# A change to a kernel

A Trainium2 kernel in raw Bass. Each change is traced through the code before it is run; then its result is given, and at the end why.

## The inputs

From the reference program:

~~~python
D_MODEL = 1024
BATCH = 1
SEQ = 256
DEPTH = 2
CHUNK = 64
N_HEADS = 16
N_KV_HEADS = 4
HEAD_DIM = 64
GROUP = N_HEADS // N_KV_HEADS
ATTN_WIDTH = N_HEADS * HEAD_DIM
KV_WIDTH = N_KV_HEADS * HEAD_DIM
WINDOW = 128
WINDOW_CHUNKS = WINDOW // CHUNK
ROPE_THETA = 10000.0
LRU_WIDTH = D_MODEL
LRU_BLOCKS = 16
LRU_BLOCK_DIM = LRU_WIDTH // LRU_BLOCKS
CONV_WIDTH = 4
LRU_C = 8.0
D_FF = ((8 * D_MODEL // 3 + 255) // 256) * 256
IN_WIDTH = 2 * LRU_WIDTH + ATTN_WIDTH + 2 * KV_WIDTH + 2 * D_MODEL
EPS = 1e-6
NEG_INF = -1e30
kernel_name = "hawk_swa_sink_parallel_hybrid"
_drawn_inputs = setup_inputs
def setup_inputs(seed: int = 0) -> dict:
    key = jax.random.key(seed)
    ks = jax.random.split(key, 24)
    f32 = jnp.float32
    def nrm(k, shape, fan_in):
        return jax.random.normal(k, shape, f32) * (fan_in ** -0.5)
    def gain(k):
        return 1.0 + 0.02 * jax.random.normal(k, (DEPTH, D_MODEL), f32)
    x = jax.random.normal(ks[0], (BATCH, SEQ, D_MODEL), f32)
    start = jax.random.randint(ks[1], (BATCH,), 0, 1024, dtype=jnp.int32) * CHUNK
    positions = start[:, None] + jnp.arange(SEQ, dtype=jnp.int32)[None, :]
    a0 = jax.random.uniform(ks[2], (DEPTH, LRU_WIDTH), f32, 0.9, 0.999)
    u0 = a0 ** (1.0 / LRU_C)
    lru_lambda = jnp.log(u0) - jnp.log1p(-u0)
    return {
        "x": x,
        "positions": positions,
        "pre_mix_g": gain(ks[3]),
        "w_in": nrm(ks[4], (DEPTH, D_MODEL, IN_WIDTH), D_MODEL),
        "conv_w": nrm(ks[5], (DEPTH, CONV_WIDTH, LRU_WIDTH), CONV_WIDTH),
        "conv_b": 0.01 * jax.random.normal(ks[6], (DEPTH, LRU_WIDTH), f32),
        "lru_wa": nrm(ks[7], (DEPTH, LRU_BLOCKS, LRU_BLOCK_DIM, LRU_BLOCK_DIM), LRU_BLOCK_DIM),
        "lru_ba": 0.01 * jax.random.normal(ks[8], (DEPTH, LRU_BLOCKS, LRU_BLOCK_DIM), f32),
        "lru_wx": nrm(ks[9], (DEPTH, LRU_BLOCKS, LRU_BLOCK_DIM, LRU_BLOCK_DIM), LRU_BLOCK_DIM),
        "lru_bx": 0.01 * jax.random.normal(ks[10], (DEPTH, LRU_BLOCKS, LRU_BLOCK_DIM), f32),
        "lru_lambda": lru_lambda,
        "attn_sinks": 0.5 * jax.random.normal(ks[11], (DEPTH, N_HEADS), f32),
        "w_pa": nrm(ks[12], (DEPTH, LRU_WIDTH, D_MODEL), LRU_WIDTH),
        "w_pb": nrm(ks[13], (DEPTH, ATTN_WIDTH, D_MODEL), ATTN_WIDTH),
        "w_o": nrm(ks[14], (DEPTH, D_MODEL, D_MODEL), D_MODEL),
        "post_mix_g": gain(ks[15]),
        "pre_ffn_g": gain(ks[16]),
        "w_ffn_gate": nrm(ks[17], (DEPTH, D_MODEL, D_FF), D_MODEL),
        "w_ffn_up": nrm(ks[18], (DEPTH, D_MODEL, D_FF), D_MODEL),
        "w_ffn_down": nrm(ks[19], (DEPTH, D_FF, D_MODEL), D_FF),
        "post_ffn_g": gain(ks[20]),
    }
def setup_inputs(seed=0):
    import zlib
    import numpy as np
    out = dict(_drawn_inputs(seed))
    spreads = {}
    factors = {'lru_ba': 23.346, 'lru_bx': 8.0, 'attn_sinks': 8.0, 'post_ffn_g': 3.559}
    for name, (base, spread) in spreads.items():
        noise = np.random.default_rng([zlib.crc32(name.encode()), seed]).standard_normal(out[name].shape)
        drawn = base * np.exp(spread * noise) if base else spread * noise
        out[name] = __import__('jax').numpy.asarray(drawn.astype(out[name].dtype))
    for name, factor in factors.items():
        out[name] = (out[name] * factor).astype(out[name].dtype)
    return out
~~~

## The kernel

This version passes the check below. Parts that the changes do not touch are left out, as marked.

~~~python
from contextlib import ExitStack
import numpy as np
import concourse.bass as bass
from concourse import mybir
P = 128
F32 = mybir.dt.float32
F32R = mybir.dt.float32r
I32 = mybir.dt.int32
ALU = mybir.AluOpType
ACT = mybir.ActivationFunctionType
AX = mybir.AxisListType
HEAD_DIM = 64
CHUNK = 64
# ... lines 14 to 19 left out
RAW = 3
RING = 4
PANEL = 2048
class Signal:
    def __init__(self, sem, per_layer, start=0):
        self.sem, self.per_layer, self.start = sem, per_layer, start
    def at(self, layer, n):
        assert 1 <= n <= self.per_layer
        return self.sem, layer * self.per_layer + (self.start + n)
def panel_plan(groups):
    plan = [("kv", 0), ("kv", 1), ("q0", 0), ("q0", 1)]
# ... lines 31 to 44 stand in the diff
    uses = four("xn") + [("u", 0), ("u", 1), ("u", 2), ("gates", 0), ("gates", 1), ("u", 3)]
    uses += [("gates", 2), ("gates", 3)] + [("gates", c) for c in range(4, 8)] + four("gate_a")
    uses += four("gelu") + four("gate_b")
    uses += [("pv", 0), ("pv", 1), ("pa", 0), ("pa", 1), ("pv", 2), ("pv", 3)]
# ... lines 49 to 58 stand in the diff
    _, S, D = x.shape
    DEPTH = w_in.shape[0]
    NT = S // P
    KD = D // P
    GROUPS = w_ffn_gate.shape[2] // 512
    TAIL_COL = 512 * GROUPS
    NH = attn_sinks.shape[1]
    NC = S // CHUNK
    CW = conv_w.shape[1]
    assert (S, D, NT, KD, NH, NC, CW) == (256, 1024, 2, 8, 16, 4, 4)
    assert w_ffn_gate.shape[2] == TAIL_COL + 256
    PLAN = panel_plan(GROUPS)
    NPAN = len(PLAN)
    AT = {name: n for n, name in enumerate(PLAN)}
    COL_U, COL_G, COL_Q, COL_KV, COL_GA, COL_GB = 0, 1024, 2048, 3072, 3584, 4608
    with ExitStack() as ctx:
        def sb(name, shape, dt=F32):
            return ctx.enter_context(nc.sbuf_tensor(name, shape, dt))
        def sem(name):
            return ctx.enter_context(nc.semaphore(name))
        def signal(name, per_layer, start=0):
            return Signal(sem(name), per_layer, start)
        raw = sb("weights_raw", [P, RAW, PANEL])
        w_hi = sb("weights_hi", [P, RING, PANEL], F32R)
        w_lo = sb("weights_lo", [P, RING, PANEL], F32R)
        XA = [sb(f"act_a_{s}", [P, KD, S], F32R) for s in ("hi", "lo")]
# ... lines 85 to 89 left out
        IG = sb("lru_i", [P, KD, S])
        AG = sb("lru_a", [P, KD, S])
        KTOK = sb("k_tok", [P, NT, 4, P])
        VT = sb("v_tok", [P, NT, 256])
        VS = sb("v_shifted", [P, 256])
        QT = sb("q_feat", [P, KD, S])
        KT = sb("k_feat", [P, 4, S])
        GT = sb("temps", [P, 2, 512])
# ... lines 98 to 120 left out
        half_r2 = sb("half_rstd_squared", [P, 2])
        idle = sb("unread", [P, 1])
        mhalf = sb("minus_half", [P, 1])
        sm = sb("softmax_small", [P, 4, 6, 8])
# ... lines 125 to 130 stand in the diff
            return ring[:, slot, :].rearrange("p (k f) -> p k f", k=kc)
        xn_hi, xn_lo = XA
        z_hi, z_lo = XB
        thA = QTOK
        gate_w = QT[:, 0:4, :].rearrange("p a (b d) -> p (a b) d", b=2)
# ... lines 136 to 143 stand in the diff
            return U[:, k:k + 2, CW - 1:]
        q_rows = QT[:, :, :].rearrange("p (c a) s -> p c (a s)", c=NC)
# ... lines 146 to 153 left out
            return (0, CHUNK) if c == 0 else (CHUNK * (c - 1), 2 * CHUNK)
# ... lines 155 to 161 stand in the diff
            BEFORE.append(LAST_OF.get(slot % RING))
            LAST_OF[slot % RING] = n
# ... lines 164 to 174 stand in the diff
        gate_w_loaded = signal("gate_weights_loaded", 64)
# ... lines 176 to 179 left out
        xs_done = signal("normed_tile_done", 4)
# ... lines 181 to 222 left out
        x_done = signal("x_updated", 4)
# ... lines 224 to 226 left out
        f_gate = signal("silu_done", 2 * GROUPS + 2)
        f_up = signal("ffn_product_done", 2 * GROUPS + 2)
# ... lines 229 to 232 left out
        rows_loaded, pos_loaded, sinks_loaded, history_done = (
            sem(n) for n in ("rows_loaded", "pos_loaded", "sinks_loaded", "history_done"))
# ... lines 235 to 242 left out
        ones_done, gain_row, gain_spread = (sem(n) for n in ("ones_done", "gain_row_loaded", "gain_spread"))
# ... lines 244 to 266 stand in the diff
            if DEPTH > 2:
# ... lines 268 to 271 left out
        block = ctx.enter_context(nc.Block())
# ... lines 273 to 280 stand in the diff
                        src = w[l][512 * j:512 * j + 512, TAIL_COL:TAIL_COL + 256]
                        sp.dma_start(dst[:, :, 256 * i:256 * i + 256],
                                     src.rearrange("(k p) f -> p k f", p=P)).then_inc(sig, 16)
                    return
# ... lines 285 to 290 stand in the diff
                    w, c = {"kv": (w_in, COL_KV), "q0": (w_in, COL_Q), "q1": (w_in, COL_Q + 512),
                            "gate_a": (w_in, COL_GA), "gate_b": (w_in, COL_GB), "pa": (w_pa, 0),
                            "pb": (w_pb, 0), "fg": (w_ffn_gate, 0), "fu": (w_ffn_up, 0)}[name]
                    c += 512 * (j // 2)
                    src = w[l][512 * (j % 2):512 * (j % 2) + 512, c:c + 512]
# ... lines 296 to 307 left out
            for i, part in enumerate((conv_w.rearrange("l c (k p) -> (l c k) p", p=P),
# ... lines 309 to 318 left out
                sp.dma_start(vec_rows[row:row + part.shape[0], :], part).then_inc(rows_loaded, 16)
            load(0, 2)
            sp.dma_start(pos_i[:, :], positions.rearrange("a (t p) -> p (a t)", p=P),
                         allow_slow_non_contiguous=True).then_inc(pos_loaded, 16)
# ... lines 323 to 330 stand in the diff
                            sp.wait_ge(*x_done.at(l - 1, 4))
                        for b in range(2):
                            for i, src in enumerate((lru_wa, lru_wx)):
                                sp.dma_start(gate_w[64 * b:64 * b + 64, :, 64 * i:64 * i + 64],
                                             src[l].rearrange("(k b) d e -> b d k e", b=2)[b]
                                             ).then_inc(gate_w_loaded.sem, 16)
# ... lines 337 to 350 stand in the diff
            sp.dma_start(out[0, 0:P, :], xres[:, 0, :]).then_inc(stored, 16)
            sp.wait_ge(half_updated, 1)
            sp.dma_start(out[0, P:S, 0:512], xres[:, 1, 0:512]).then_inc(stored, 16)
            sp.wait_ge(*x_done.at(DEPTH - 1, 4))
            sp.dma_start(out[0, P:S, 512:D], xres[:, 1, 512:D]).then_inc(stored, 16)
            sp.wait_ge(stored, 48)
        @block.gpsimd
        def _(pool):
# ... lines 359 to 368 left out
            def own(ins):
                steps[0] += 1
                ins.then_inc(pool_step, 1)
                pool.wait_ge(pool_step, steps[0])
# ... lines 373 to 429 left out
            def layer(l, first, last):
# ... lines 431 to 437 left out
                for m, n in enumerate(NORM_ORDER[:4] + [6, 7] if last else NORM_ORDER):
# ... lines 439 to 442 left out
                    elif last and n == 7:
                        pool.wait_ge(*ms_done.at(l, m + 1))
                        nc.gpsimd.tensor_scalar(ms_eps[:, 7:8], mean_sq[:, 7:8], mean_sq[:, 0:1], EPS,
                                                ALU.add, ALU.add).then_inc(pool_step, 1)
                        pool.wait_ge(pool_step, l * 10 + step)
                        nc.gpsimd.tensor_tensor(rstd[:, 7:8], ms_eps[:, 7:8], mhalf[:, :],
# ... lines 449 to 454 stand in the diff
            mm = nc.tensor.matmul
            def turn_x(l, first, name, t):
                for h in range(2):
                    dst = claim(l, name, 2 * t + h)
                    if h == 0:
                        pe.wait_ge(*xs_done.at(l, first // 2 + t + 1))
                    for k in range(4):
                        f = (4 * h + k) * P
# ... lines 463 to 474 stand in the diff
                spread = mm(acc[:, 2 + h, :], ones_row, GT[0:1, h, :], start=True, stop=True)
# ... lines 476 to 492 left out
            def layer(l, first, last_layer):
                def split_ready(n):
                    pe.wait_ge(*split_done.at(l, n + 1))
                def f_product(name, j, hi, lo):
                    n = AT[name, j]
                    dst = claim(l, name, j)
                    split_ready(n)
                    wh, wl = t_panel(w_hi, SLOT[n], KD), t_panel(w_lo, SLOT[n], KD)
                    for c in range(2):
                        o = dst[:, c * S:c * S + S]
                        for k in range(KD):
                            h, w = wh[:, k, c * P:c * P + P], wl[:, k, c * P:c * P + P]
                            mm(o, h, hi[:, k, :], start=k == 0, stop=False)
                            mm(o, h, lo[:, k, :], start=False, stop=False)
                            last = mm(o, w, hi[:, k, :], start=False, stop=k == KD - 1)
                    last.then_inc(panel_used.sem, 1)
# ... lines 509 to 520 left out
                def t_product(name, j, dsts, hi, lo):
                    split_ready(AT[name, j])
                    for t in range(NT):
                        last = t_panel_product(name, j, dsts[t], hi, lo, t)
                    last.then_inc(panel_used.sem, 1)
                def t_pair(name, c, hi, lo, between=None):
                    dsts = [claim(l, name, 2 * c + t)[:, :] for t in range(NT)]
                    t_product(name, 2 * c, dsts, hi, lo)
                    if between:
                        between()
                    t_product(name, 2 * c + 1, dsts, hi, lo)
                def tile_pass(t, parts, hi, lo, before_last=None, xa=None, halved=()):
                    for i, (name, j0, dst) in enumerate(parts):
                        if dst is None:
                            dst = claim(l, name, j0 + t)[:, :]
                        for j in (j0, j0 + 1):
# ... lines 537 to 541 left out
                            if t == 0 and name in halved:
                                pe.wait_ge(*head_split.at(l, j - j0 + 1))
                                t_panel_product(name, j, dst, hi, lo, t, range(2))
                                ks = range(2, 4)
# ... lines 546 to 548 left out
                            if t == NT - 1:
# ... lines 550 to 555 stand in the diff
                        for half in halves:
                            cols = slice(512 * half, 512 * half + 512)
# ... lines 558 to 626 left out
                def turn_f(c):
                    for t in range(NT):
# ... lines 629 to 635 stand in the diff
                                                       f_prod_t[:, 2 * (c % 2) + t, k * P:k * P + P], ident[:, :])
                        if nk == 4 or t == 1:
                            last.then_inc(f_turned.sem, 1)
# ... lines 639 to 711 left out
                    tile_pass(t, [("pb", 2, claim(l, "pb", 2 + t)[:, :])], xn_hi, xn_lo)
# ... lines 713 to 717 left out
                for t in range(NT):
                    for j in range(4):
# ... lines 720 to 730 left out
                        if t == NT - 1:
                            last.then_inc(panel_used.sem, 1)
                        elif j == 3:
                            last.then_inc(tile0.sem, 1)
# ... lines 735 to 752 stand in the diff
                        turn_f(GROUPS)
# ... lines 754 to 770 left out
        def _(act):
            step = [0]
            def own(ins):
                step[0] += 1
                ins.then_inc(act_step, 1)
                act.wait_ge(act_step, step[0])
            activate = nc.scalar.activation
            act.dma_start(GT[0:1, :, :].rearrange("o h f -> o (h f)"), pre_mix_g[0:1, :]).then_inc(gain_row, 16)
            def signalled(ins, sem, value):
# ... lines 780 to 787 stand in the diff
                                   accum_out=mean_sq[:, n:n + 1]), sem, value)
# ... lines 789 to 816 left out
            def layer(l, first, last_layer):
                step[0] = 0
                def done(ins, sig, n):
                    ins.then_inc(sig.sem, 1)
                def panels_hi(used):
                    for n in SPLIT_AT[used]:
                        act.wait_ge(*panel_used.at(l, used + 1))
                        split_hi(l, n)
# ... lines 825 to 834 left out
                def two(t, j):
                    return t[:, 2 * j:2 * j + 2, :]
# ... lines 837 to 931 left out
                def silu_tanh(c, t):
                    name, width = ("fg", 512) if c < GROUPS else ("fgu", 256)
                    sig, n = multiplied(name, c % GROUPS if c < GROUPS else 0, t)
                    act.wait_ge(*sig.at(l, n))
                    if c:
                        act.wait_ge(*f_gate.at(l, 2 * c + t - 1))
                    if c == 0:
                        act.wait_ge(*rstd_done.at(l, 2 + 2 * t))
# ... lines 940 to 945 stand in the diff
                            act.wait_ge(*f_turned.at(l, 2 * c + t + 1))
                            k = 4 * (c % 2)
                            done(activate(z_hi[:, k:k + 4, P * t:P * t + P], four(bank("turn_f", 2 * c + t)[:, :]),
                                          ACT.Copy, scale=2.0), f_hi_done, 2 * c + t + 1)
                    else:
                        act.wait_ge(*f_turned.at(l, 2 * c + 1))
                        k = 4 * (c % 2)
                        ps = bank("turn_f", 2 * c)[:, :].rearrange("p (t k s) -> p k t s", t=2, k=2)
                        done(activate(z_hi[:, k:k + 2, :].rearrange("p k (t s) -> p k t s", t=2), ps, ACT.Copy,
                                      scale=2.0), f_hi_done, 2 * c + 1)
                for n, (name, j) in enumerate(PLAN[:AT["down", 2 * GROUPS - 3]]):
# ... lines 957 to 973 left out
                    if (name, j) == ("wo", 3):
                        panels_hi(n - 1)
                        act.wait_ge(*panel_used.at(l, n + 1))
                        norm(3, 4, acc[:, 2:4, :].rearrange("p b f -> p (b f)"))
                        panels_hi(n)
                    if name == "fg" and j < 2:
                        silu_tanh(0, j)
# ... lines 981 to 990 stand in the diff
# ... lines 991 to 1031 left out
                    if (name, j) == ("wo", 3):
# ... lines 1033 to 1041 stand in the diff
                def next_hi(n):
                    act.wait_ge(*panel_used.at(l, LAST_OF[n] + 1))
                    split_hi(l + 1, n)
                if not last_layer:
                    act.wait_ge(*x_done.at(l, 3))
# ... lines 1047 to 1069 left out
        def _(dve):
# ... lines 1071 to 1075 left out
            def own(ins):
                count(ins)
                dve.wait_ge(dve_step, step[0])
            def signalled(ins, sem, value):
                ins.then_inc(sem, 1)
# ... lines 1081 to 1088 stand in the diff
                v.scalar_tensor_tensor(QTOK[:, t, :], xres[:, t, :], rstd[:, column:column + 1], g_pre[:, :],
                                       ALU.mult, ALU.mult).then_inc(xs_done.sem, 1)
            def xa_lo(l, first, name, t, halves=range(2)):
                for h in halves:
                    m = first + 2 * t + h + 1
                    dve.wait_ge(*xa_hi_done.at(l, m))
                    cols = slice(P * t, P * t + P)
# ... lines 1096 to 1140 left out
            def layer(l, first, last_layer):
                step[0] = 0
                def done(ins, sig, n):
                    ins.then_inc(sig.sem, 1)
                def panels_lo(used):
                    for n in SPLIT_AT[used]:
                        split_lo(l, n)
                def two(t, j):
                    return t[:, 2 * j:2 * j + 2, :]
# ... lines 1150 to 1338 left out
                    done(v.scalar_tensor_tensor(pair(GT[:, t, :]), thB(c, t), 1.0, pair(bank("pb", 2 * c + t)[:, :]),
                                                ALU.add, ALU.mult), yb_read, 2 * c + t + 1)
# ... lines 1341 to 1343 left out
                def m_lo_part(c, t):
                    dve.wait_ge(*m_hi_done.at(l, 2 * c + t + 1))
                    ks, cols = slice(4 * c, 4 * c + 4), slice(P * t, P * t + P)
                    done(v.scalar_tensor_tensor(z_lo[:, ks, cols], four(bank("turn_m", 2 * c + t)[:, :]), 0.5,
# ... lines 1348 to 1372 stand in the diff
                        for t in range(NT):
                            dve.wait_ge(*f_hi_done.at(l, 2 * c + t + 1))
                            cols = slice(P * t, P * t + P)
                            done(v.scalar_tensor_tensor(z_lo[:, k:k + 4, cols], four(bank("turn_f", 2 * c + t)[:, :]),
                                                        2.0, bits(z_hi[:, k:k + 4, cols]), ALU.mult, ALU.subtract),
                                 f_done, 2 * c + t + 1)
                        return
                    dve.wait_ge(*f_hi_done.at(l, 2 * c + 1))
                    ps = bank("turn_f", 2 * c)[:, :].rearrange("p (t k s) -> p t k s", t=2, k=2)
                    for t in range(NT):
                        cols = slice(P * t, P * t + P)
                        ins = v.scalar_tensor_tensor(z_lo[:, k:k + 2, cols], ps[:, t, :, :], 2.0,
                                                     bits(z_hi[:, k:k + 2, cols]), ALU.mult, ALU.subtract)
                        if t == 0:
                            own(ins)
                    done(ins, f_done, 2 * c + 1)
                if not first:
                    layer_vectors()
                for n, (name, j) in enumerate(PLAN[:AT["down", 2 * GROUPS - 3]]):
# ... lines 1392 to 1425 left out
                    elif name == "fg" and j % 2:
                        silu(j // 2, 0)
# ... lines 1428 to 1440 stand in the diff
                        decay_rates()
# ... lines 1442 to 1482 left out
# ... lines 1483 to 1492 stand in the diff
                if not last_layer:
# ... lines 1494 to 1512 left out
def kernel(**inputs):
# ... lines 1514 to 1517 left out
    for name in INS:
        a = np.ascontiguousarray(inputs[name])
        arrays[f"in_{name}"] = a
        args.append(nc.dram_tensor(f"in_{name}", a.shape, mybir.dt.from_np(a.dtype), kind="ExternalInput").ap())
    shape = inputs["x"].shape
    args.append(nc.dram_tensor("out_0", shape, F32, kind="ExternalOutput").ap())
# ... lines 1524 to 1526 left out
~~~

## The check

Each version is built for the chip and then run in the instruction-level simulator with its race detector on. The run must end, and the outputs must be finite and agree with the reference within bounds. A version can fail by a data race, a semaphore race, a deadlock, NaN or inf, wrong values, a read of memory that it has not written, or a refusal by the build. The simulator fills memory that was never written with NaN and refuses most reads of bytes that still belong to an earlier tile.

## Change 1, to the kernel above

~~~diff
--- before.py
+++ after.py
@@ -31,14 +31,27 @@
     plan += [("u", j) for j in range(4)] + [("q1", 0), ("q1", 1)]
     for name in ("gate_a", "gelu", "gate_b", "pa", "pb", "wo"):
         plan += [(name, j) for j in range(4)]
-    for c in range(groups):
-        plan += [("fg", 2 * c), ("fg", 2 * c + 1), ("fu", 2 * c), ("fu", 2 * c + 1)]
-        if c:
-            plan += [("down", 2 * c - 2), ("down", 2 * c - 1)]
-    plan.remove(("down", 2 * groups - 3))
-    plan += [("fgu", 0), ("fgu", 1)]
+    plan += [("fg", 0), ("fg", 1), ("fu", 0), ("fu", 1)]
+    plan += [("fg", 2), ("fg", 3), ("s", 0), ("s", 1), ("down", 0), ("s", 2), ("fg", 4), ("s", 3), ("fg", 5)]
+    plan += [("s", 4), ("s", 5), ("down", 1), ("s", 6)]
+    plan += [("fg", 6), ("fg", 7), ("s", 7), ("s", 8), ("down", 2), ("s", 9), ("down", 3), ("fg", 8), ("s", 10)]
+    plan += [("fg", 9), ("s", 11), ("down", 4), ("s", 12), ("down", 5), ("s", 13)]
+    plan += [("fgu", 0), ("fgu", 1), ("down", 6)]
     plan += [("down", j) for j in range(2 * groups - 3, 2 * groups + 1)]
     return plan
+def block_loads(plan):
+    loads = []
+    for name, j in plan:
+        if name != "s":
+            loads.append((name, j))
+        elif j % 7 == 0:
+            u = 4 * (j // 7)
+            loads += [("b", u), ("b", u + 2)]
+        elif j % 7 == 1:
+            loads.append(("b", 4 * (j // 7) + 1))
+        elif j % 7 == 2:
+            loads.append(("b", 4 * (j // 7) + 3))
+    return loads
 def work_bank_uses(groups):
     def four(name):
         return [(name, n) for n in range(4)]
@@ -49,10 +62,14 @@
     uses += [("pa", 2), ("pa", 3), ("pb", 0), ("pb", 1), ("pb", 2), ("turn_m", 0)]
     uses += [("turn_m", 1), ("pb", 3), ("turn_m", 2), ("turn_m", 3)]
     uses += [("h", 0), ("h", 1), ("fg", 0), ("fu", 0), ("h", 2), ("h", 3), ("fg", 1), ("fu", 1)]
-    for c in range(1, groups):
-        uses += [(name, 2 * d + t) for name, d in (("fg", c), ("fu", c), ("turn_f", c - 1)) for t in range(2)]
-    n = 2 * groups
-    return uses + [("fgu", 0), ("fgu", 1), ("turn_f", n - 2), ("turn_f", n - 1), ("turn_f", n)]
+    uses = [(use, k % 4) for k, use in enumerate(uses)]
+    def two(name, n, b):
+        return [((name, n), b), ((name, n + 1), b + 1)]
+    uses += two("fg", 2, 2) + two("turn_f", 0, 0) + [(("sa", 0), 0), (("sb", 0), 1), (("sd", 0), 1)] + two("fg", 4, 2)
+    uses += two("fg", 6, 2) + two("turn_f", 2, 0) + [(("sa", 1), 0), (("sb", 1), 1)] + two("turn_f", 4, 2)
+    uses += [(("sd", 1), 1)] + two("fg", 8, 2)
+    uses += two("fgu", 0, 2) + two("turn_f", 6, 0) + two("turn_f", 8, 0) + [(("turn_f", 10), 2)]
+    return uses
 def trunk(nc, x, positions, pre_mix_g, w_in, conv_w, conv_b, lru_wa, lru_ba, lru_wx, lru_bx,
           lru_lambda, attn_sinks, w_pa, w_pb, w_o, post_mix_g, pre_ffn_g, w_ffn_gate, w_ffn_up,
           w_ffn_down, post_ffn_g, out):
@@ -125,6 +142,7 @@
         with nc.sbuf_tensor("q_tok", [P, NT, D], F32) as QTOK, nc.sbuf_tensor("lru_u", [P, KD, S + CW - 1], F32) as U:
             pass
         xs_both = sb("x_sums", [P, 2, 4, 4, P], F32R)
+        xs_hi, xs_lo = xs_both[:, 0, :, :, :], xs_both[:, 1, :, :, :]
         def bits(ap):
             return ap.bitcast(F32)
         def t_panel(ring, slot, kc):
@@ -136,8 +154,16 @@
         junk = KTOK[:, :, :, :].rearrange("p t g d -> p (t g d)")
         h_lru = U[:, :, CW - 1:]
         merged = IG[:, :, :].rearrange("p (t k) s -> p t (k s)", t=NT)
-        f_th_t = IG[:, 0:4, :].rearrange("p (t k) s -> p t (k s)", t=NT)
-        f_silu_t = IG[:, 4:8, :].rearrange("p (t k) s -> p t (k s)", t=NT)
+        f_th_t = KT[:, :, :].rearrange("p (t k) s -> p t (k s)", t=NT)
+        f_silu_t = IG[:, :, :].rearrange("p (b k) s -> p b (k s)", b=4)
+        x_whole = AG[:, :, :]
+        s_first, s_third = (KTOK[:, i, :, :] for i in range(2))
+        s_second, s_fourth = (GT[:, i, :].rearrange("p (k s) -> p k s", k=4) for i in range(2))
+        p1_t, p5_t, u2_t = VT[:, :, :].rearrange("p t f -> p (t f)"), GT[:, 0, :], GT[:, 1, :]
+        def raw_slot(s):
+            if s < RAW:
+                return raw[:, s, :]
+            return (QT, AG)[s - RAW][:, :, :].rearrange("p k s -> p (k s)")
         f_prod_t = UC[:, :, :].rearrange("p (b k) s -> p b (k s)", b=4)
         def thB(c, t):
             k = 4 * t + 2 * c
@@ -155,7 +181,7 @@
         work = [ctx.enter_context(nc.psum_tensor(f"work_{b}", [P, 512], F32)) for b in range(4)]
         acc = ctx.enter_context(nc.psum_tensor("acc", [P, 4, 512], F32))
         SLOT, BEFORE, LAST_OF, slot = [], [], {}, 0
-        skips = [AT["fg", 2 * c] for c in range(2, 2 + -NPAN % RING)]
+        skips = [AT["pa", 0], AT["pb", 0], AT["fgu", 0]][:-NPAN % RING]
         for n in range(NPAN):
             slot += n in skips
             SLOT.append(slot % RING)
@@ -164,11 +190,38 @@
             slot += 1
         assert slot % RING == 0
         SPLIT_AT = {n: [m for m in range(RING, NPAN) if max(m - RING, BEFORE[m]) == n] for n in range(NPAN)}
-        LOADED, total = [], [0] * RAW
-        for n, (name, _) in enumerate(PLAN):
-            total[n % RAW] += 32 if name == "fgu" else 16
-            LOADED.append(total[n % RAW])
-        raw_loaded = [signal(f"raw_loaded_{s}", total[s]) for s in range(RAW)]
+        LOADS = block_loads(PLAN)
+        def read_last(load):
+            name, j = load
+            if name != "b":
+                return AT[load]
+            u = 7 * (j // 4)
+            return (AT["s", u + 6], AT["s", u + 3] + 1, AT["s", u + 5], AT["s", u + 4] + 1)[j % 4]
+        SLOTS = RAW + 2
+        RAW_OF, LOADED_AT, PRIOR, total, holder = {}, {}, [], [0] * SLOTS, [None] * SLOTS
+        for i, load in enumerate(LOADS):
+            free = [s for s in range(SLOTS) if holder[s] is None and
+                    (s < RAW or i >= LOADS.index(("b", 0)) + (0, 2)[s - RAW])]
+            if free:
+                s = free[0]
+            else:
+                s = min((s for s in range(SLOTS) if holder[s] is not None), key=lambda s: holder[s])
+            PRIOR.append((s, holder[s]))
+            holder[s] = read_last(load)
+            total[s] += 32 if load[0] == "fgu" else 16
+            RAW_OF[load], LOADED_AT[load] = s, total[s]
+        assert [RAW_OF[LOADS[i]] for i in range(4)] == [0, 1, 2, 0]
+        SOURCE = [(("b", 4 * (j // 7) + (0, 1, 0, 0, 3, 2, 0)[j % 7]) if name == "s" else (name, j)) for name, j in PLAN]
+        RAWS = [RAW_OF[load] for load in SOURCE]
+        LOADED = [LOADED_AT[load] for load in SOURCE]
+        SUMS = {("s", 7 * u + i): 4 * u + m for u in range(2) for i, m in ((2, 1), (3, 2), (6, 3), (5, 4))}
+        raw_loaded = [signal(f"raw_loaded_{s}", total[s]) for s in range(SLOTS)]
+        summed = signal("block_sum_done", 8)
+        xs_summed = signal("x_sum_done", 4)
+        xs_hi_done = signal("x_sum_hi_done", 4)
+        xs_split = signal("x_sum_split_done", 4)
+        s_copied = signal("unit_part_copied", 6)
+        s_added = signal("unit_part_added", 6)
         hi_done = signal("panel_hi_done", NPAN)
         split_done = signal("panel_split_done", NPAN)
         panel_used = signal("panel_used", NPAN)
@@ -244,23 +297,40 @@
         dve_step, act_step, pool_step, stored = (
             sem(n) for n in ("dve_step", "act_step", "pool_step", "stored"))
         USES = work_bank_uses(GROUPS)
-        USE = {name: n for n, name in enumerate(USES)}
+        BANK = dict(USES)
+        USED_BEFORE, holds = {}, {}
+        for use, b in USES:
+            USED_BEFORE[use] = holds.get(b)
+            holds[b] = use
+        PRODUCTS = [(0, 0), (0, 1)] + [p for c in (1, 3) for p in ((c, 0), (c + 1, 0), (c + 1, 1), (c, 1))]
+        PRODUCTS += [(GROUPS, 0), (GROUPS, 1)]
+        PRODUCT = {p: n + 1 for n, p in enumerate(PRODUCTS)}
         FREED_BY = {"xn": (xa_done, 0), "u": (u_done, 0), "gates": (gates_done, 0),
                     "gelu": (g_read, 0), "gate_a": (gate_th, 0), "gate_b": (gate_th, 4),
                     "pv": (o_done, 0), "pa": (ya_read, 0), "pb": (yb_read, 0), "turn_m": (m_lo_done, 0),
                     "h": (xa_done, 4), "fg": (f_gate, 0), "fu": (f_up, 0), "fgu": (f_up, 2 * GROUPS),
                     "turn_f": (f_done, 0)}
+        def freed_by(use):
+            name, n = use
+            if name == "sa":
+                return f_up, PRODUCT[2 * n + 1, 1]
+            if name in ("sb", "sd"):
+                return s_added, 3 * n + (1 if name == "sb" else 2)
+            sig, first = FREED_BY[name]
+            return sig, first + n + 1
         def bank(name, n):
             if name == "turn":
                 return acc[:, 2 + n % 2, :]
-            return work[USE[name, n] % 4]
+            return work[BANK[name, n]]
         def multiplied(name, c, t):
             first = {("kv", 0): 1, ("q0", 0): 2, ("pb", 1): 3, ("fg", 0): 5, ("fu", 0): 6}.get((name, c))
             if t == 0 and first:
                 return tile0, first
             return panel_used, AT[name, 2 * c + 1] + 1
+        UP_AT = {1: (1, 0), 4: (2, 0), 5: (2, 1), 6: (1, 1)}
         SCORES_AT = [("gelu", 0), ("gelu", 2), ("gate_b", 0), ("gate_b", 2)]
         SOFTMAX_AT = [("gelu", 1), ("gelu", 3), ("gate_b", 1), ("gate_b", 3)]
+        TURNED_AT = {("fg", 2): 0, ("fg", 6): 1, ("s", 8): 2, ("fgu", 0): 3, ("fgu", 1): 4}
         NORM_ORDER = [2, 3, 4, 5, 6, 0, 7, 1]
         def for_layers(eng, layer):
             layer(0, True, DEPTH == 1)
@@ -273,8 +343,8 @@
         @block.sync
         def _(sp):
             def load(l, n):
-                name, j = PLAN[n]
-                sig, slot = raw_loaded[n % RAW].sem, raw[:, n % RAW, :]
+                name, j = LOADS[n]
+                sig, slot = raw_loaded[RAW_OF[name, j]].sem, raw_slot(RAW_OF[name, j])
                 if name == "fgu":
                     dst = slot.rearrange("p (k f) -> p k f", k=4)
                     for i, w in enumerate((w_ffn_gate, w_ffn_up)):
@@ -285,6 +355,9 @@
                 if name in ("u", "gelu"):
                     c = {"u": COL_U, "gelu": COL_G}[name] + 256 * j
                     src = w_in[l][:, c:c + 256]
+                elif name == "b":
+                    c = 512 * (2 * (j // 4) + 1 + (j % 4) // 2)
+                    src = w_ffn_up[l][512 * (j % 2):512 * (j % 2) + 512, c:c + 512]
                 elif name in ("wo", "down"):
                     src = (w_o if name == "wo" else w_ffn_down)[l][256 * j:256 * j + 256, :]
                 else:
@@ -323,8 +396,14 @@
             sp.dma_start(sink_rows[:, :, :], attn_sinks.rearrange("l h -> (l h)").partition_broadcast(P)
                          .rearrange("p (l h) -> p l h", l=DEPTH)).then_inc(sinks_loaded, 16)
             def layer(l, first, last):
-                for n in range(RAW, NPAN):
-                    sp.wait_ge(*split_done.at(l, n - RAW + 1))
+                for n in range(RAW, len(LOADS)):
+                    slot, last_read = PRIOR[n]
+                    if last_read is not None:
+                        sp.wait_ge(*split_done.at(l, last_read + 1))
+                    elif slot == RAW:
+                        sp.wait_ge(*x_done.at(l, 2))
+                    else:
+                        sp.wait_ge(*xs_summed.at(l, 4))
                     load(l, n)
                     if n == RAW:
                         if not first:
@@ -337,14 +416,15 @@
                     if n == 4 + RING + RAW:
                         sp.dma_start(g_pre[:, :], pre_ffn_g[l].partition_broadcast(P)).then_inc(pre_loaded.sem, 16)
                         sp.dma_start(g_post[:, :], post_mix_g[l].partition_broadcast(P)).then_inc(post_loaded.sem, 16)
-                    if n == AT["fg", 2] + RING + RAW:
+                    if LOADS[n] == ("fg", 3):
+                        sp.wait_ge(*xs_done.at(l, 4))
                         sp.dma_start(g_post[:, :], post_ffn_g[l].partition_broadcast(P)).then_inc(post_loaded.sem, 16)
                         if not last:
                             sp.dma_start(g_pre[:, :], pre_mix_g[l + 1].partition_broadcast(P)
                                          ).then_inc(pre_loaded.sem, 16)
                 if not last:
                     for n in range(RAW):
-                        sp.wait_ge(*split_done.at(l, 1 + max(m for m in range(NPAN) if m % RAW == n)))
+                        sp.wait_ge(*split_done.at(l, 1 + holder[n]))
                         load(l + 1, n)
             for_layers(sp, layer)
             sp.wait_ge(*x_done.at(DEPTH - 1, 3))
@@ -449,6 +529,10 @@
                                                 ALU.pow).then_inc(rstd_done.sem, 1)
                     else:
                         rstd_of(n, ms_done.at(l, m + 1), l * 10 + step)
+                if not last:
+                    pool.wait_ge(*x_done.at(l, 4))
+                    nc.gpsimd.memset(U[:, :, 0:CW - 1], 0.0).then_inc(history_done, 1)
+                    pool.wait_ge(history_done, l + 2)
             for_layers(pool, layer)
         @block.tensor
         def _(pe):
@@ -463,12 +547,10 @@
                         last = nc.tensor.transpose(dst[:, k * P:k * P + P], QTOK[:, t, f:f + P], ident[:, :])
                     last.then_inc(turned.sem, 1)
             def claim(l, name, n):
-                k = USE[name, n]
-                if k >= 4:
-                    before, m = USES[k - 4]
-                    freed, first = FREED_BY[before]
-                    pe.wait_ge(*freed.at(l, first + m + 1))
-                return work[k % 4]
+                if USED_BEFORE[name, n]:
+                    freed, m = freed_by(USED_BEFORE[name, n])
+                    pe.wait_ge(*freed.at(l, m))
+                return bank(name, n)
             pe.wait_ge(ones_done, 1)
             pe.wait_ge(gain_row, 16)
             for h in range(2):
@@ -550,6 +632,42 @@
                                 last.then_inc(panel_used.sem, 1)
                         if t == 0:
                             last.then_inc(tile0.sem, 1)
+                def s_product(u, i):
+                    n = AT["s", 7 * u + i]
+                    wh, wl = t_panel(w_hi, SLOT[n], 4), t_panel(w_lo, SLOT[n], 4)
+                    if i == 0:
+                        dst = claim(l, "sa", u)
+                    elif i == 1:
+                        dst = claim(l, "sb", u)
+                    elif i == 2:
+                        dst = claim(l, "sd", u)
+                    elif i == 3:
+                        dst = bank("sa", u)
+                        pe.wait_ge(*s_copied.at(l, 3 * u + 1))
+                    elif i == 4:
+                        dst = bank("sd", u)
+                        pe.wait_ge(*s_copied.at(l, 3 * u + 2))
+                    elif i == 5:
+                        dst = bank("sa", u)
+                        pe.wait_ge(*s_copied.at(l, 3 * u + 3))
+                    else:
+                        dst = bank("sa", u)
+                        pe.wait_ge(*s_added.at(l, 3 * u + 3))
+                    if i == 2:
+                        pe.wait_ge(*xs_split.at(l, 4))
+                    split_ready(n)
+                    for k in range(4):
+                        if i in (0, 1, 6):
+                            ks, cols = k + (0 if i == 0 else 4), slice(P if i == 6 else 0, 2 * P if i == 6 else P)
+                            xh, xl = xn_hi[:, ks, cols], xn_lo[:, ks, cols]
+                        else:
+                            which = {2: 0, 3: 2, 4: 3, 5: 1}[i]
+                            xh, xl = xs_hi[:, which, k, :], xs_lo[:, which, k, :]
+                        adds = i >= 3
+                        mm(dst[:, :], xh, wh[:, k, :], start=k == 0 and not adds, stop=False, skip_group_check=adds)
+                        mm(dst[:, :], xh, wl[:, k, :], start=False, stop=False, skip_group_check=adds)
+                        last = mm(dst[:, :], xl, wh[:, k, :], start=False, stop=k == 3, skip_group_check=adds)
+                    last.then_inc(panel_used.sem, 1)
                 def row_panel(n, k0, hi, lo, t, first, final, halves=range(2)):
                     wh, wl = t_panel(w_hi, SLOT[n], 2), t_panel(w_lo, SLOT[n], 2)
                     for kk in range(2):
@@ -629,7 +747,7 @@
                         nk = 4 if c < GROUPS else 2
                         if nk == 4 or t == 0:
                             dst = claim(l, "turn_f", 2 * c + t)
-                        pe.wait_ge(*f_up.at(l, 2 * c + t + 1))
+                        pe.wait_ge(*f_up.at(l, PRODUCT[c, t]))
                         for k in range(nk):
                             col = (k + (t * nk if nk == 2 else 0)) * P
                             last = nc.tensor.transpose(dst[:, col:col + P],
@@ -735,18 +853,28 @@
                 for t in range(NT):
                     tile_pass(t, [("fg", 0, None), ("fu", 0, None)], xn_hi, xn_lo,
                               (lambda: turn_x(l, 4, "h", 1)) if t == 0 else None, xa=4)
-                for c in range(1, GROUPS):
-                    t_pair("fg", c, xn_hi, xn_lo)
-                    t_pair("fu", c, xn_hi, xn_lo, between=lambda: turn_f(c - 1))
-                    if c == 1:
-                        pe.wait_ge(*x_done.at(l, 2))
-                    for j in (2 * c - 2, 2 * c - 1):
-                        if j == 2 * GROUPS - 3:
-                            continue
+                for n in range(AT["fg", 2], AT["down", 2 * GROUPS - 3]):
+                    name, j = PLAN[n]
+                    if name in ("fg", "fgu"):
+                        if j % 2 == 0:
+                            gate_banks = [claim(l, name, j + t)[:, :] for t in range(NT)]
+                        elif name == "fg" and (j // 2) % 2 == 1:
+                            turn_f(j // 2 - 1)
+                        elif name == "fgu":
+                            turn_f(GROUPS - 2)
+                        t_product(name, j, gate_banks, xn_hi, xn_lo)
+                        if (name, j) == ("fgu", 1):
+                            turn_f(GROUPS - 1)
+                    elif name == "s":
+                        s_product(j // 7, j % 7)
+                        if j == 8:
+                            turn_f(2)
+                    else:
+                        if j == 0:
+                            pe.wait_ge(*x_done.at(l, 2))
                         for t in range(NT):
                             last = down_panel(j, t, j == 0, False)
                         last.then_inc(panel_used.sem, 1)
-                t_pair("fgu", 0, xn_hi, xn_lo, between=lambda: turn_f(GROUPS - 1))
                 end = 2 * GROUPS
                 for j in range(end - 3, end + 1):
                     if j == end - 1:
@@ -780,8 +908,11 @@
                 ins.then_inc(sem, 1)
                 act.wait_ge(sem, value)
             def split_hi(l, n):
-                act.wait_ge(*raw_loaded[n % RAW].at(l, LOADED[n]))
-                activate(w_hi[:, SLOT[n], :], raw[:, n % RAW, :], ACT.Copy).then_inc(hi_done.sem, 1)
+                if PLAN[n] in SUMS:
+                    act.wait_ge(*summed.at(l, SUMS[PLAN[n]]))
+                else:
+                    act.wait_ge(*raw_loaded[RAWS[n]].at(l, LOADED[n]))
+                activate(w_hi[:, SLOT[n], :], raw_slot(RAWS[n]), ACT.Copy).then_inc(hi_done.sem, 1)
             def mean_square(n, src, sem, value):
                 scale = (2 if n in (3, 5) else 1) * D ** -0.5
                 signalled(activate(junk[:, :], src, ACT.Square, scale=scale,
@@ -940,6 +1071,19 @@
                     ps = bank(name, 2 * c + t if c < GROUPS else t)[:, 0:width]
                     done(activate(f_th_t[:, t, 0:width], ps, ACT.Tanh, scale=rstd[:, 3 + 2 * t:4 + 2 * t]),
                          f_th, 2 * c + t + 1)
+                def x_sums_hi():
+                    for i in range(4):
+                        act.wait_ge(*xs_summed.at(l, i + 1))
+                        done(activate(xs_hi[:, i, :, :], (s_first, s_third, s_second, s_fourth)[i], ACT.Copy),
+                             xs_hi_done, i + 1)
+                def unit_copy(u, i):
+                    name, step_, dst = {0: ("sa", 1, p1_t), 2: ("sd", 2, p5_t), 3: ("sa", 3, u2_t)}[i]
+                    act.wait_ge(*panel_used.at(l, AT["s", 7 * u + i] + 1))
+                    if u:
+                        act.wait_ge(*f_up.at(l, PRODUCT[2 * u, 1] if i == 2 else PRODUCT[2 * u - (i == 0), 0]))
+                    elif i == 2:
+                        act.wait_ge(*xs_split.at(l, 4))
+                    done(activate(dst, bank(name, u)[:, :], ACT.Copy), s_copied, 3 * u + step_)
                 def f_hi_part(c):
                     if c < GROUPS:
                         for t in range(NT):
@@ -981,10 +1125,17 @@
                     elif name == "fg" and j % 2:
                         silu_tanh(j // 2, 0)
                         silu_tanh(j // 2, 1)
-                    if name == "fu" and j % 2 == 0 and j or (name, j) == ("fgu", 0):
-                        f_hi_part(j // 2 - 1 if name == "fu" else GROUPS - 1)
-                    if (name != "wo" or j < 2) and (name, j) != ("fgu", 1):
+                    if (name, j) == ("fgu", 1):
+                        silu_tanh(GROUPS, 0)
+                        silu_tanh(GROUPS, 1)
+                    if name == "s" and j % 7 in (0, 2, 3):
+                        unit_copy(j // 7, j % 7)
+                    if name != "wo" or j < 2:
                         panels_hi(n)
+                    if (name, j) == ("fg", 1):
+                        x_sums_hi()
+                    if (name, j) in TURNED_AT:
+                        f_hi_part(TURNED_AT[name, j])
                     if first and (name, j) == ("q0", 1):
                         sines()
                     if name == "gelu" and j or (name, j) == ("gate_b", 0):
@@ -1033,9 +1184,6 @@
                         act.wait_ge(*x_done.at(l, 2))
                         norm(4, 5, xres[:, 1, :])
                         xa_hi(l, 4, "h", 1)
-                silu_tanh(GROUPS, 0)
-                silu_tanh(GROUPS, 1)
-                panels_hi(AT["fgu", 1])
                 f_hi_part(GROUPS)
                 act.wait_ge(*tile0.at(l, 7))
                 norm(5, 6, acc[:, 0:2, :].rearrange("p b f -> p (b f)"))
@@ -1081,8 +1229,16 @@
                 dve.wait_ge(sem, value)
             def split_lo(l, n):
                 dve.wait_ge(*hi_done.at(l, n + 1))
-                v.tensor_tensor(w_lo[:, SLOT[n], :], raw[:, n % RAW, :], bits(w_hi[:, SLOT[n], :]),
+                v.tensor_tensor(w_lo[:, SLOT[n], :], raw_slot(RAWS[n]), bits(w_hi[:, SLOT[n], :]),
                                 ALU.subtract).then_inc(split_done.sem, 1)
+                name, j = PLAN[n]
+                if name == "s" and j % 7 in (0, 2, 3, 4):
+                    block_sum(l, j // 7, j % 7)
+            def block_sum(l, u, i):
+                to, what = {0: (0, 2), 2: (0, 3), 3: (0, 1), 4: (2, 3)}[i]
+                dve.wait_ge(*raw_loaded[RAW_OF["b", 4 * u + what]].at(l, LOADED_AT["b", 4 * u + what]))
+                into = raw_slot(RAW_OF["b", 4 * u + to])
+                v.tensor_tensor(into, into, raw_slot(RAW_OF["b", 4 * u + what]), ALU.add).then_inc(summed.sem, 1)
             def normed(l, column, ready, t, gains):
                 dve.wait_ge(*ready)
                 dve.wait_ge(*pre_loaded.at(l, 16 * gains))
@@ -1348,25 +1504,64 @@
                                                 bits(z_hi[:, ks, cols]), ALU.mult, ALU.subtract),
                          m_lo_done, 2 * c + t + 1)
                 def silu(c, t):
-                    if c:
-                        dve.wait_ge(*f_up.at(l, 2 * c + t - 1))
+                    if c > 1:
+                        dve.wait_ge(*f_up.at(l, PRODUCT[c - 2, t]))
                     dve.wait_ge(*f_th.at(l, 2 * c + t + 1))
                     ps = bank("fg", 2 * c + t)[:, :] if c < GROUPS else bank("fgu", t)[:, 0:256]
                     w = 512 if c < GROUPS else 256
-                    done(v.scalar_tensor_tensor(f_silu_t[:, t, 0:w], f_th_t[:, t, 0:w], 1.0, ps, ALU.add, ALU.mult),
-                         f_gate, 2 * c + t + 1)
+                    done(v.scalar_tensor_tensor(f_silu_t[:, 2 * (c % 2) + t, 0:w], f_th_t[:, t, 0:w], 1.0, ps,
+                                                ALU.add, ALU.mult), f_gate, 2 * c + t + 1)
                 def f_product(c, t):
-                    if c < GROUPS:
+                    if c == 0:
                         sig, n = multiplied("fu", c, t)
                         dve.wait_ge(*sig.at(l, n))
                         ps, w = bank("fu", 2 * c + t)[:, :], 512
+                    elif c < GROUPS:
+                        u = (c - 1) // 2
+                        if (c % 2, t) == (1, 1):
+                            dve.wait_ge(*panel_used.at(l, AT["s", 7 * u + 6] + 1))
+                            ps, w = bank("sa", u)[:, :], 512
+                        else:
+                            ps, w = unit_add(u, c % 2, t), 512
                     else:
                         ps, w = bank("fgu", t)[:, 256:512], 256
                     dve.wait_ge(*f_gate.at(l, 2 * c + t + 1))
                     if c == 0:
                         dve.wait_ge(*rstd_done.at(l, 2 + 2 * t))
-                    done(v.scalar_tensor_tensor(f_prod_t[:, 2 * (c % 2) + t, 0:w], f_silu_t[:, t, 0:w],
-                                                half_r2[:, t:t + 1], ps, ALU.mult, ALU.mult), f_up, 2 * c + t + 1)
+                    done(v.scalar_tensor_tensor(f_prod_t[:, 2 * (c % 2) + t, 0:w],
+                                                f_silu_t[:, 2 * (c % 2) + t, 0:w],
+                                                half_r2[:, t:t + 1], ps, ALU.mult, ALU.mult), f_up, PRODUCT[c, t])
+                def unit_add(u, odd, t):
+                    if odd:
+                        dve.wait_ge(*panel_used.at(l, AT["s", 7 * u + 1] + 1))
+                        dve.wait_ge(*s_copied.at(l, 3 * u + 1))
+                        done(v.tensor_tensor(p1_t, bank("sb", u)[:, :], p1_t, ALU.add), s_added, 3 * u + 1)
+                        dve.wait_ge(*s_added.at(l, 3 * u + 1))
+                        return p1_t
+                    name, part, i, m = ("sd", u2_t, 4, 2) if t == 0 else ("sa", p5_t, 5, 3)
+                    dve.wait_ge(*panel_used.at(l, AT["s", 7 * u + i] + 1))
+                    dve.wait_ge(*s_copied.at(l, 3 * u + 3))
+                    done(v.scalar_tensor_tensor(part, bank(name, u)[:, :], -1.0, part, ALU.mult, ALU.subtract),
+                         s_added, 3 * u + m)
+                    dve.wait_ge(*s_added.at(l, 3 * u + m))
+                    return part
+                def x_sums():
+                    def block(k, t):
+                        return x_whole[:, 4 * k:4 * k + 4, P * t:P * t + P]
+                    own(v.tensor_tensor(x_whole, bits(xn_hi[:, :, :]), bits(xn_lo[:, :, :]), ALU.add))
+                    done(v.tensor_tensor(s_first, block(1, 1), block(0, 1), ALU.subtract), xs_summed, 1)
+                    done(v.tensor_tensor(s_third, block(0, 0), block(0, 1), ALU.subtract), xs_summed, 2)
+                    dve.wait_ge(*xs_summed.at(l, 1))
+                    done(v.scalar_tensor_tensor(s_second, s_first, -1.0, block(0, 0), ALU.mult, ALU.subtract),
+                         xs_summed, 3)
+                    dve.wait_ge(*xs_summed.at(l, 3))
+                    done(v.scalar_tensor_tensor(s_fourth, block(1, 0), -1.0, s_second, ALU.mult, ALU.subtract),
+                         xs_summed, 4)
+                def x_sums_lo():
+                    for i in range(4):
+                        dve.wait_ge(*xs_hi_done.at(l, i + 1))
+                        done(v.tensor_tensor(xs_lo[:, i, :, :], (s_first, s_third, s_second, s_fourth)[i],
+                                             bits(xs_hi[:, i, :, :]), ALU.subtract), xs_split, i + 1)
                 def f_lo_part(c):
                     k = 4 * (c % 2)
                     if c < GROUPS:
@@ -1428,13 +1623,21 @@
                         silu(j // 2, 1)
                     if (name, j) == ("fu", 1):
                         f_product(0, 1)
-                    elif name == "fu" and j % 2:
-                        f_product(j // 2, 0)
-                        f_product(j // 2, 1)
-                    if name == "fu" and j % 2 == 0 and j or (name, j) == ("fgu", 0):
-                        f_lo_part(j // 2 - 1 if name == "fu" else GROUPS - 1)
-                    if (name != "wo" or j < 2) and (name, j) != ("fgu", 1):
+                    if name == "s" and j % 7 in UP_AT:
+                        c, t = UP_AT[j % 7]
+                        f_product(2 * (j // 7) + c, t)
+                    if (name, j) == ("fgu", 1):
+                        for t in range(NT):
+                            silu(GROUPS, t)
+                            f_product(GROUPS, t)
+                    if name != "wo" or j < 2:
                         panels_lo(n)
+                    if (name, j) == ("fg", 0):
+                        x_sums()
+                    if (name, j) == ("fu", 0):
+                        x_sums_lo()
+                    if (name, j) in TURNED_AT:
+                        f_lo_part(TURNED_AT[name, j])
                     if not first and (name, j) == ("kv", 0):
                         rope("q0", 0)
                     if first and (name, j) == ("kv", 1):
@@ -1483,10 +1686,6 @@
                     if (name, j) == ("wo", 3):
                         panels_lo(n)
                         xa_lo(l, 4, "h", 1)
-                for t in range(NT):
-                    silu(GROUPS, t)
-                    f_product(GROUPS, t)
-                panels_lo(AT["fgu", 1])
                 f_lo_part(GROUPS)
                 gained(5, 3, 0, 2)
                 add_branch(5, 6, 3, 0)
~~~

### Trace

1. The hunks, in order.
- Plan: GROUPS is 2816 // 512 = 5. The order becomes fg/s/down mixed, `block_loads` lists the weight loads, and `work_bank_uses` returns (use, bank) pairs.
- Views: `xs_hi/xs_lo`, `f_th_t` on KT, `f_silu_t` on all of IG, `x_whole` on AG, the sums on KTOK and GT, `p1_t` on VT, `p5_t/u2_t` on GT, and raw slots 3 and 4 on QT and AG.
- Slots and signals: `skips`, `PRIOR`, `RAW_OF`, `SUMS`, six new signals.
- Banks: `USED_BEFORE`, `freed_by`, `PRODUCT`, `TURNED_AT`.
- Sync queue: loads by `LOADS` and `PRIOR`, with a new wait for g_post.
- GpSimd: zeroing of U's history columns after x_done 4.
- TensorE: `claim`, `s_product`, the f_up wait in `turn_f`, and the new feed-forward loop.
- ScalarE: `split_hi`, `x_sums_hi`, `unit_copy`, the moved tanh and f_hi_part calls.
- VectorE: `block_sum`, doubled silu slots, `unit_add`, `x_sums`, `x_sums_lo`, the moved calls.

2. Plan count. kv, q0, u and q1 give 10; six names of four give 34; fg0, fg1, fu0, fu1 give 38. Then fg2=38, fg3=39, s0=40, s1=41, down0=42, s2=43, fg4=44, s3=45, fg5=46, s4=47, s5=48, down1=49, s6=50, fg6=51, fg7=52, s7=53, s8=54, and so on to down10=72. NPAN is 73, `-73 % 4` is 3, three skips are taken, and 76 % 4 == 0 satisfies the assert.

3. Does the seven-product scheme give the right sums? Let the x blocks be A (token tile, contraction half) and the weights B11=b0, B21=b1, B12=b2, B22=b3. The sums are s_first = A22-A21, s_third = A11-A21, s_second = A21-A22-A11, s_fourth = A11+A22-A12-A21. Raw b0 becomes B11+B12, then adds B22, then B21; b2 becomes B12+B22. For even columns at t=0, `-sd - u2` expands with B11 cancelling, A11 on B12 and A12 on B22. At t=1, `-sa - p5` gives A21·B12 + A22·B22. The last odd product gives A21·B11 + A22·B21. The algebra holds.

4. Do the accumulating products lose their partial sums? `adds = i >= 3` gives `start=False`, and bank 0 keeps "sa" from s0 onwards. The Trainium skill's PSUM page says a matmul without first_mm adds where the bit is set. "sb" and "sd" live in bank 1, so their start does not clear bank 0. Reads between are held off by s_copied 3u+1, 3u+2, 3u+3 and by s_added 3u+3. This closes.

5. Are `p1_t`, `p5_t` and `u2_t` overwritten early in unit 1? `unit_copy(1, 0)` waits f_up PRODUCT[1,0], i=2 waits PRODUCT[2,1], and i=3 waits PRODUCT[2,0]; those are exactly the last readers. In unit 0, i=2 waits xs_split 4, which covers the GT sums. Closed by those waits.

6. Do the raw slots on QT and AG have owners? Their first loads wait x_done 2 and xs_summed 4; later reuse waits `split_done.at(l, last_read + 1)`. AG's last sum read is s_fourth's, which is the xs_summed 4 increment. This closes for AG on the printed lines; QT's older readers are mostly in left-out lines.

7. The bank sequence from `uses`, for banks 2 and 3: fg(2,3), fg(4,5), fg(6,7), turn_f(4,5), fg(8,9), fgu(0,1), turn_f 10 on bank 2. For banks 0 and 1: turn_f(0,1), sa0/sb0/sd0, turn_f(2,3), sa1/sb1/sd1, turn_f(6,7), turn_f(8,9). Since `turn_f(c)` claims `2 * c + t`, uses 2 and 3 belong to `turn_f(1)` and should follow fg 6 and 7.

8. The new TensorE loop, run by hand.
- n=38, fg2: j even, so `gate_banks` become banks 2 and 3.
- n=39, fg3: j // 2 = 1, odd, so `turn_f(j // 2 - 1)` is `turn_f(0)`. It claims uses 0 and 1 in banks 0 and 1. This is as listed.
- n=44 and 46, fg4 and fg5: j // 2 = 2 is even, so no turn is made.
- n=51, fg6: claims uses fg 6 and 7, banks 2 and 3, and the first half of the contraction is multiplied in.
- n=52, fg7: j // 2 = 3, and 3 % 2 == 1, so the call is `turn_f(3 - 1)` = `turn_f(2)`.

9. Is that call the intended one? The consumers say otherwise: `TURNED_AT` has ("fg", 6): 1 and ("s", 8): 2, and `s_product`'s caller runs `turn_f(2)` at j == 8. The remaining calls are `turn_f(3)` and `turn_f(4)` at fgu1. So `turn_f(1)` is called nowhere, and `turn_f(2)` twice.

10. What does `turn_f(2)` meet at fg7? Its first step at t=0 is `dst = claim(l, "turn_f", 4)`. Bank 2's holder before that use is ("fg", 6), and `freed_by` gives f_gate, 0 + 6 + 1 = 7. The wait is f_gate >= 7 in layer 0. Chunks 0, 1 and 2 give six increments; the seventh is `silu(3, 0)`.

11. Can `silu(3, 0)` run? It waits f_th 7, from `silu_tanh(3, 0)` on ScalarE. That takes `multiplied("fg", 3, 0)`; (fg, 3) is not in the tile0 table, so it waits panel_used.at(0, AT["fg", 7] + 1) = 53. The 53rd increment is the last matmul of `t_product("fg", 7, ...)`, issued by TensorE only after `turn_f(2)` returns. TensorE's wait precedes that matmul in its own stream, so the circle is closed: TensorE waits f_gate 7, VectorE waits f_th 7, ScalarE waits panel_used 53.

12. Could an extra increment of one of these open it? f_gate increments only in `silu`, once per (c, t); panel_used increments once per panel in plan order, so 52 is its value after fg6. f_th has one printed increment per (c, t). Nothing else in the printed code raises them.

13. Could something fail before fg7? The x sums use KTOK, AG and GT after VectorE's `xa_lo` for tile 1, which waits for ScalarE's xa_hi after its norm that wrote junk on KTOK; the GT readers rest partly on left-out lines. `f_silu_t` has four slots and `silu` waits PRODUCT[c-2, t] before reuse. `f_th_t` waits the preceding f_gate. No earlier failure follows from the printed lines.

14. Forecast: the unit arithmetic, accumulation and buffer reuse hold, but layer 0 should stop at fg7 on every schedule. `turn_f(j // 2 - 1)` asks for chunk 2 and waits for banks 2 and 3 to be freed while the fg product filling them is half issued. A possible race in unprinted neighbours ranks below that certain circle of waits. The expected first failure is a deadlock.

Verdict before the run: it deadlocks (chance of passing: 3 in 100).

### Result

The version deadlocked.

~~~text
DeadlockException: Deadlock detected!
simulate(): machine quiescent with 18 timeline(s) still parked — deadlock:
  core 0 I-182: parked on SemWait { wait: SyncWait { sync_type: semaphore, id: 112, ant_name: Some("panel_split_done"), wait_mode: sem_ge_imm, wait_value: Some(58), wait_reg: None }, receive_overhead_ns: 0 }
  core 0 I-2348: parked on SemWait { wait: SyncWait { sync_type: semaphore, id: 167, ant_name: Some("silu_done"), wait_mode: sem_ge_imm, wait_value: Some(7), wait_reg: None }, receive_overhead_ns: 12 }
  core 0 I-510: parked on SemWait { wait: SyncWait { sync_type: semaphore, id: 117, ant_name: Some("mean_square_done"), wait_mode: sem_ge_imm, wait_value: Some(7), wait_reg: None }, receive_overhead_ns: 35 }
  core 0 I-5576: parked on SemWait { wait: SyncWait { sync_type: semaphore, id: 169, ant_name: Some("ffn_turned"), wait_mode: sem_ge_imm, wait_value: Some(3), wait_reg: None }, receive_overhead_ns: 8 }
[cut]
~~~

## Trying a fix

Steps 8 to 11 found this: `turn_f(j // 2 - 1)` gives 2 at fg7. The message's `silu_done` >= 7 is the claim's wait on `f_gate`, and `ffn_turned` >= 3 awaits the chunk 1 turn that never comes. The repair must supply `turn_f(1)` there. The message is cut.

~~~diff
--- before.py
+++ after.py
@@ -860,5 +860,5 @@
                             gate_banks = [claim(l, name, j + t)[:, :] for t in range(NT)]
                         elif name == "fg" and (j // 2) % 2 == 1:
-                            turn_f(j // 2 - 1)
+                            turn_f(j // 4)
                         elif name == "fgu":
                             turn_f(GROUPS - 2)
~~~

`j // 4` gives 0 at fg3 and 1 at fg7, so chunks 0 to 5 are each turned once and in order. `turn_f(1)` claims banks 0 and 1 after `f_up` 6 and `s_added` 2, both raised within unit 0. The later claims also close when counted through fgu1. What remains is a race or a wrong value in unit 1, in the reuse of QT or KT, or at the layer change, none of which the first run reached. Chance of passing: 80 in 100.

The patched version passed the check.

The pass confirms that the index was the only fault the check meets; the patched version was not run on a chip. The patch cures the fault and gives up no printed overlap or part of the change. One claim of the forecast is false: "none of which the first run reached". In layer 0 that run had already written `f_th_t` on KT and loaded the first block panel into QT.

## Why change 1 failed

The deciding rule is that a wait can end only if what raises its count does not itself stand behind that wait. The claim in `turn_f(2)` needs `silu(3, 0)`, which VectorE reaches only after `f_lo_part(1)`. That call needs `f_hi_part(1)` on ScalarE, which needs the third `f_turned`, and TensorE raises it only after the claim. Placing `turn_f(2)` after fg7's products would therefore not have freed it: the chunk 1 turn would still be missing. The claim also stands ahead of the products that `silu(3, 0)` reads, which would block it even without the parked consumers. Before the change, the loop ran `turn_f(c - 1)` for every c between the two fu panels, after both fg panels of chunk c had been issued.

A chip would hang too: the Trainium skill's page on debugging hangs names unsatisfiable semaphore waits as a cause. No chip run is shown.

The trace in hindsight. Steps 8 to 10 decided it.

Step 11, "ScalarE waits panel_used 53", is false, as is its closed circle through that wait: ScalarE never reaches `silu_tanh(3, 0)`. It parks earlier, at fg6, in `f_hi_part(1)` on `f_turned` 3. By the same code VectorE stops in `f_lo_part(1)` on `f_hi_done` 3, not "f_th 7". TensorE's own wait is as the step gives it.

Step 9, "The remaining calls are `turn_f(3)` and `turn_f(4)`", omits `turn_f(GROUPS)`, chunk 5.

Steps 6 and 13 rested partly on left-out lines. The patched version's pass settles those doubts for the simulator only. Step 13 found no second fault.

To carry over. When a loop over chunks is rewritten as a list of panels, evaluate every chunk index expression at each trip against the consumers' table, and check that no bank claim waits for work that lies behind the claim itself, whether through the rest of a half-issued product or through an engine that is waiting for the turn the claim belongs to.
